# A spare SBUF room for one expert's last weight quarter, with the slab grown and the final-gain load moved to another queue

A Trainium2 kernel in raw Bass, reviewed for correctness before it was run.

## The reference

~~~python
import math
import jax, jax.numpy as jnp
from jax import lax
import numpy as np
D_MODEL = 1024
BATCH = 1
SEQ = 256
DEPTH = 1
RNN_WIDTH = 1024
RNN_BLOCKS = 16
RNN_BLOCK_DIM = RNN_WIDTH // RNN_BLOCKS
CONV_WIDTH = 4
LRU_C = 8.0
N_HEADS = 8
HEAD_DIM = 128
ATTN_WIDTH = N_HEADS * HEAD_DIM
ROPE_DIM = HEAD_DIM // 4
ROPE_THETA = 500000.0
MOBA_BLOCK = 256
MOBA_TOPK = 3
Q_CHUNK = 256
N_EXPERTS = 32
TOP_K = 4
D_EXPERT = 1024
SWIGLU_LIMIT = 7.0
SWIGLU_ALPHA = 1.702
EXPERT_ROWS = 256
EPS = 1e-6
NEG = -1e30
kernel_name = 'hybrid_rglru_moba_moe'
def rms_norm(x, g):
    xf = x.astype(jnp.float32)
    y = xf * lax.rsqrt(jnp.mean(xf * xf, axis=-1, keepdims=True) + EPS)
    return (y * g.astype(jnp.float32)).astype(x.dtype)
def causal_depthwise_conv(x, w, b):
    s = x.shape[1]
    xp = jnp.pad(x, ((0, 0), (CONV_WIDTH - 1, 0), (0, 0)))
    y = b
    for tap in range(CONV_WIDTH):
        y = y + xp[:, tap:tap + s] * w[tap]
    return y
def rg_lru(x, wx, bx, wa, ba, a_param):
    bsz, s, c = x.shape
    xb = x.reshape(bsz, s, RNN_BLOCKS, RNN_BLOCK_DIM)
    gate_x = jax.nn.sigmoid(jnp.einsum('bsgi,gij->bsgj', xb, wx).reshape(bsz, s, c) + bx)
    gate_a = jax.nn.sigmoid(jnp.einsum('bsgi,gij->bsgj', xb, wa).reshape(bsz, s, c) + ba)
    log_a = -LRU_C * gate_a.astype(jnp.float32) * jax.nn.softplus(-a_param.astype(jnp.float32))
    a = jnp.exp(log_a)
    u = jnp.sqrt(-jnp.expm1(2.0 * log_a)) * (gate_x * x).astype(jnp.float32)
    def combine(left, right):
        a_l, b_l = left
        a_r, b_r = right
        return a_l * a_r, a_r * b_l + b_r
    _, h = lax.associative_scan(combine, (a, u), axis=1)
    return h.astype(x.dtype)
def partial_rotary(x):
    s = x.shape[1]
    half = ROPE_DIM // 2
    inv_freq = ROPE_THETA ** (-jnp.arange(half, dtype=jnp.float32) * (2.0 / ROPE_DIM))
    ang = jnp.arange(s, dtype=jnp.float32)[:, None] * inv_freq[None, :]
    cos = jnp.cos(ang)[:, None, :]
    sin = jnp.sin(ang)[:, None, :]
    xf = x.astype(jnp.float32)
    x1 = xf[..., :half]
    x2 = xf[..., half:ROPE_DIM]
    out = jnp.concatenate([x1 * cos - x2 * sin, x2 * cos + x1 * sin, xf[..., ROPE_DIM:]], axis=-1)
    return out.astype(x.dtype)
def moba_attention(q, k, v):
    bsz, s, h, d = q.shape
    nb = -(-s // MOBA_BLOCK)
    s_pad = nb * MOBA_BLOCK
    topk = min(MOBA_TOPK, nb)
    scale = 1.0 / math.sqrt(d)
    def to_heads(t):
        return jnp.pad(t, ((0, 0), (0, s_pad - s), (0, 0), (0, 0))).transpose(0, 2, 1, 3)
    qh, kh, vh = to_heads(q), to_heads(k), to_heads(v)
    qb = qh.reshape(bsz, h, nb, MOBA_BLOCK, d)
    kb = kh.reshape(bsz, h, nb, MOBA_BLOCK, d)
    vb = vh.reshape(bsz, h, nb, MOBA_BLOCK, d)
    s_own = jnp.einsum('bhnqd,bhnkd->bhnqk', qb, kb).astype(jnp.float32) * scale
    causal = jnp.tril(jnp.ones((MOBA_BLOCK, MOBA_BLOCK), dtype=bool))
    s_own = jnp.where(causal, s_own, NEG)
    lse_own = jax.nn.logsumexp(s_own, axis=-1)
    p_own = jnp.exp(s_own - lse_own[..., None]).astype(vb.dtype)
    o_own = jnp.einsum('bhnqk,bhnkd->bhnqd', p_own, vb).reshape(bsz, h, s_pad, d).astype(jnp.float32)
    lse_own = lse_own.reshape(bsz, h, s_pad)
    k_mean = jnp.mean(kb.astype(jnp.float32), axis=3)
    gate = jnp.einsum('bhsd,bhnd->bhsn', qh.astype(jnp.float32), k_mean)
    q_block = jnp.arange(s_pad, dtype=jnp.int32) // MOBA_BLOCK
    past = jnp.arange(nb, dtype=jnp.int32)[None, :] < q_block[:, None]
    gate = jnp.where(past, gate, NEG)
    _, sel = lax.top_k(gate, topk)
    valid = sel < q_block[:, None]
    flat_sel = sel + (jnp.arange(bsz * h, dtype=jnp.int32) * nb).reshape(bsz, h, 1, 1)
    k_flat = kb.reshape(bsz * h * nb, MOBA_BLOCK, d)
    v_flat = vb.reshape(bsz * h * nb, MOBA_BLOCK, d)
    n_chunks = bsz * h * s_pad // Q_CHUNK
    def attend_selected(args):
        qc, ic, vc = args
        kg = k_flat[ic]
        vg = v_flat[ic]
        sc = jnp.einsum('cd,cjkd->cjk', qc, kg).astype(jnp.float32) * scale
        sc = jnp.where(vc[:, :, None], sc, NEG).reshape(Q_CHUNK, topk * MOBA_BLOCK)
        lse = jax.nn.logsumexp(sc, axis=-1)
        p = jnp.exp(sc - lse[:, None]).reshape(Q_CHUNK, topk, MOBA_BLOCK).astype(vg.dtype)
        return jnp.einsum('cjk,cjkd->cd', p, vg).astype(jnp.float32), lse
    o_sel, lse_sel = lax.map(attend_selected, (qh.reshape(n_chunks, Q_CHUNK, d),
                                               flat_sel.reshape(n_chunks, Q_CHUNK, topk),
                                               valid.reshape(n_chunks, Q_CHUNK, topk)))
    o_sel = o_sel.reshape(bsz, h, s_pad, d)
    lse_sel = lse_sel.reshape(bsz, h, s_pad)
    lse = jnp.logaddexp(lse_own, lse_sel)
    o = jnp.exp(lse_own - lse)[..., None] * o_own + jnp.exp(lse_sel - lse)[..., None] * o_sel
    return o[:, :, :s].transpose(0, 2, 1, 3).reshape(bsz, s, h * d).astype(q.dtype)
def moe_ffn(xn, router_w, router_b, w_gu, b_gu, w_down, b_down):
    bsz, s, d = xn.shape
    n_tok = bsz * s
    xt = xn.reshape(n_tok, d)
    logits = (xt @ router_w).astype(jnp.float32) + router_b.astype(jnp.float32)
    top_val, top_idx = lax.top_k(logits, TOP_K)
    gates = jax.nn.softmax(top_val, axis=-1)
    n_assign = n_tok * TOP_K
    e_flat = top_idx.reshape(-1).astype(jnp.int32)
    tok_flat = jnp.arange(n_assign, dtype=jnp.int32) // TOP_K
    w_flat = gates.reshape(-1)
    order = jnp.argsort(e_flat)
    e_s, tok_s, w_s = e_flat[order], tok_flat[order], w_flat[order]
    counts = jnp.zeros((N_EXPERTS,), jnp.int32).at[e_flat].add(1)
    start = jnp.cumsum(counts) - counts
    padded = ((counts + EXPERT_ROWS - 1) // EXPERT_ROWS) * EXPERT_ROWS
    pend = jnp.cumsum(padded)
    pstart = pend - padded
    dest = pstart[e_s] + (jnp.arange(n_assign, dtype=jnp.int32) - start[e_s])
    n_rows = n_assign + N_EXPERTS * EXPERT_ROWS
    n_blk = n_rows // EXPERT_ROWS
    row_tok = jnp.full((n_rows,), n_tok, jnp.int32).at[dest].set(tok_s)
    row_w = jnp.zeros((n_rows,), jnp.float32).at[dest].set(w_s)
    blk_start = jnp.arange(n_blk, dtype=jnp.int32) * EXPERT_ROWS
    blk_expert = jnp.minimum(jnp.sum(blk_start[:, None] >= pend[None, :], axis=1), N_EXPERTS - 1)
    x_rows = jnp.concatenate([xt, jnp.zeros((1, d), xt.dtype)], axis=0)[row_tok]
    x_rows = x_rows.reshape(n_blk, EXPERT_ROWS, d)
    def expert_block(args):
        xb, e = args
        gu = xb @ w_gu[e] + b_gu[e]
        x_glu = jnp.minimum(gu[:, :D_EXPERT], SWIGLU_LIMIT)
        x_lin = jnp.clip(gu[:, D_EXPERT:], -SWIGLU_LIMIT, SWIGLU_LIMIT)
        act = x_glu * jax.nn.sigmoid(SWIGLU_ALPHA * x_glu) * (x_lin + 1.0)
        return act @ w_down[e] + b_down[e]
    y_blocks = lax.map(expert_block, (x_rows, blk_expert))
    y_rows = y_blocks.reshape(n_rows, d) * row_w[:, None].astype(y_blocks.dtype)
    y = jax.ops.segment_sum(y_rows, row_tok, num_segments=n_tok + 1)[:n_tok]
    return y.reshape(bsz, s, d)
def setup_inputs(seed: int = 0) -> dict:
    key = jax.random.key(seed)
    ks = jax.random.split(key, 21)
    f32 = jnp.float32
    def nrm(k, shape, scale):
        return jax.random.normal(k, shape, f32) * scale
    in_cols = 2 * RNN_WIDTH + 3 * ATTN_WIDTH + 2 * D_MODEL
    u = jax.random.uniform(ks[9], (DEPTH, RNN_WIDTH), f32, minval=0.9, maxval=0.999)
    s_lam = u ** (1.0 / LRU_C)
    return {
        'x': nrm(ks[0], (BATCH, SEQ, D_MODEL), 1.0),
        'norm_mix_g': 1.0 + nrm(ks[1], (DEPTH, D_MODEL), 0.02),
        'w_in': nrm(ks[2], (DEPTH, D_MODEL, in_cols), D_MODEL ** -0.5),
        'conv_w': nrm(ks[3], (DEPTH, CONV_WIDTH, RNN_WIDTH), CONV_WIDTH ** -0.5),
        'conv_b': nrm(ks[4], (DEPTH, RNN_WIDTH), 0.01),
        'lru_wx': nrm(ks[5], (DEPTH, RNN_BLOCKS, RNN_BLOCK_DIM, RNN_BLOCK_DIM), RNN_BLOCK_DIM ** -0.5),
        'lru_bx': nrm(ks[6], (DEPTH, RNN_WIDTH), 0.01),
        'lru_wa': nrm(ks[7], (DEPTH, RNN_BLOCKS, RNN_BLOCK_DIM, RNN_BLOCK_DIM), RNN_BLOCK_DIM ** -0.5),
        'lru_ba': nrm(ks[8], (DEPTH, RNN_WIDTH), 0.01),
        'lru_a_param': jnp.log(s_lam) - jnp.log1p(-s_lam),
        'w_proj_rnn': nrm(ks[10], (DEPTH, RNN_WIDTH, D_MODEL), RNN_WIDTH ** -0.5),
        'w_proj_attn': nrm(ks[11], (DEPTH, ATTN_WIDTH, D_MODEL), ATTN_WIDTH ** -0.5),
        'w_out': nrm(ks[12], (DEPTH, D_MODEL, D_MODEL), D_MODEL ** -0.5),
        'norm_ffn_g': 1.0 + nrm(ks[13], (DEPTH, D_MODEL), 0.02),
        'router_w': nrm(ks[14], (DEPTH, D_MODEL, N_EXPERTS), D_MODEL ** -0.5),
        'router_b': nrm(ks[15], (DEPTH, N_EXPERTS), 0.01),
        'expert_w_gu': nrm(ks[16], (DEPTH, N_EXPERTS, D_MODEL, 2 * D_EXPERT), D_MODEL ** -0.5),
        'expert_b_gu': nrm(ks[17], (DEPTH, N_EXPERTS, 2 * D_EXPERT), 0.01),
        'expert_w_down': nrm(ks[18], (DEPTH, N_EXPERTS, D_EXPERT, D_MODEL), D_EXPERT ** -0.5),
        'expert_b_down': nrm(ks[19], (DEPTH, N_EXPERTS, D_MODEL), 0.01),
        'norm_final_g': 1.0 + nrm(ks[20], (D_MODEL,), 0.02),
    }
def reference(x, norm_mix_g, w_in, conv_w, conv_b, lru_wx, lru_bx, lru_wa, lru_ba, lru_a_param,
              w_proj_rnn, w_proj_attn, w_out, norm_ffn_g, router_w, router_b,
              expert_w_gu, expert_b_gu, expert_w_down, expert_b_down, norm_final_g):
    bsz, s, _ = x.shape
    splits = [RNN_WIDTH, 2 * RNN_WIDTH, 2 * RNN_WIDTH + ATTN_WIDTH, 2 * RNN_WIDTH + 2 * ATTN_WIDTH,
              2 * RNN_WIDTH + 3 * ATTN_WIDTH, 2 * RNN_WIDTH + 3 * ATTN_WIDTH + D_MODEL]
    for layer in range(DEPTH):
        xn = rms_norm(x, norm_mix_g[layer])
        z = xn @ w_in[layer]
        rnn_x, rnn_gate, q, k, v, g_rnn, g_attn = jnp.split(z, splits, axis=-1)
        xc = causal_depthwise_conv(rnn_x, conv_w[layer], conv_b[layer])
        hr = rg_lru(xc, lru_wx[layer], lru_bx[layer], lru_wa[layer], lru_ba[layer], lru_a_param[layer])
        y_rnn = (hr * jax.nn.gelu(rnn_gate)) @ w_proj_rnn[layer]
        q = partial_rotary(q.reshape(bsz, s, N_HEADS, HEAD_DIM))
        k = partial_rotary(k.reshape(bsz, s, N_HEADS, HEAD_DIM))
        v = v.reshape(bsz, s, N_HEADS, HEAD_DIM)
        y_attn = moba_attention(q, k, v) @ w_proj_attn[layer]
        mixed = jax.nn.sigmoid(g_rnn) * y_rnn + jax.nn.sigmoid(g_attn) * y_attn
        x = x + mixed @ w_out[layer]
        hn = rms_norm(x, norm_ffn_g[layer])
        x = x + moe_ffn(hn, router_w[layer], router_b[layer], expert_w_gu[layer], expert_b_gu[layer],
                        expert_w_down[layer], expert_b_down[layer])
    return rms_norm(x, norm_final_g)
_drawn_inputs = setup_inputs
def setup_inputs(seed=0):
    import zlib
    import numpy as np
    out = dict(_drawn_inputs(seed))
    spreads = {}
    factors = {'lru_bx': 21.683,
     'lru_ba': 34.255,
     'expert_b_gu': 8.0,
     'expert_b_down': 8.0,
     'norm_final_g': 8.727,
     'router_b': 2.706}
    for name, (base, spread) in spreads.items():
        noise = np.random.default_rng([zlib.crc32(name.encode()), seed]).standard_normal(out[name].shape)
        drawn = base * np.exp(spread * noise) if base else spread * noise
        out[name] = __import__('jax').numpy.asarray(drawn.astype(out[name].dtype))
    for name, factor in factors.items():
        out[name] = (out[name] * factor).astype(out[name].dtype)
    return out
~~~

## The kernel before

This version passed the check below.

Parts that the change does not touch are left out, as marked.

~~~python
from contextlib import ExitStack
import numpy as np
import concourse.bass as bass
from concourse import mybir
D = 1024
T = 256
P = 128
KT = D // P
TT = T // P
H = 8
N_E = 32
TOP_K = 4
SLOTS = 64
PASSES = T // SLOTS
PER_PASS = N_E + 1
HALF = D // 2
EPS = 1e-6
NEG = -1e30
ROPE = 32
LRU_C = 8.0
WARM = 36
LIMIT = 7.0
ALPHA = 1.702
CONV = 4
LAND = 2
STEPS = 22
LAST_ROWS = ((0, 2), (2, 3), (3, 4))
N_BLK = 20
PIECES = 4
LOW, HIGH = -3.0e38, 3.0e38
V_GMIX, V_CONVW, V_CONVB, V_BX, V_BA, V_AP, V_GFFN, V_GROW, N_VEC = 0, 1, 5, 6, 7, 8, 9, 10, 11
GU_RUN = 4
DN_RUN = 4
def program(nc, x, vecs, rope, w_in, lru_wx, lru_wa, w_proj_rnn, w_proj_attn, w_out,
            router_w, router_b, w_gu, b_gu, w_down, b_down, norm_final_g, out):
    f32, f32r, bf16, i32 = mybir.dt.float32, mybir.dt.float32r, mybir.dt.bfloat16, mybir.dt.int32
    ALU, ACT, AX = mybir.AluOpType, mybir.ActivationFunctionType, mybir.AxisListType
    ds = bass.ds
    SCALE = float(P) ** -0.5
    ctx = ExitStack()
    with ctx:
        def sb(name, shape, dt=f32):
            return ctx.enter_context(nc.sbuf_tensor(name, shape, dt))
        def sem(name):
            return ctx.enter_context(nc.semaphore(name))
        KB = 1024
        slab0 = -(-nc.sbuf_base // 32) * 32
        sb("slab", [P, 204 * KB // 4])
        def at(name, kb, shape, dt=f32):
            return nc.alloc_sbuf_tensor_at(name, shape, dt, offset=slab0 + int(kb * KB))
        land = [at(f"land{i}", 16 * i, [P, KT, 512]) for i in range(LAND)]
        w_hi = at("w_hi", 32, [P, PIECES, KT, P], f32r)
        w_lo = at("w_lo", 48, [P, PIECES, KT, P], f32r)
        w_hi_rows = at("w_hi_rows", 32, [P, PIECES, 2, 512], f32r)
        w_lo_rows = at("w_lo_rows", 48, [P, PIECES, 2, 512], f32r)
        xc = at("xc", 64, [P, KT, T])
        sx = at("sx", 72, [P, KT, T])
# ... lines 58 to 70 left out
        rot = [at("rot_q", 144, [ROPE, H, T]), at("rot_k", 152, [ROPE, H, T])]
        mix_hi, mix_lo = at("mix_hi", 168, [P, KT, T], f32r), at("mix_lo", 176, [P, KT, T], f32r)
        x1T, hn = at("x1T", 184, [P, KT, T]), at("hn", 168, [P, TT, D])
        wx_bd, wa_bd = at("wx_bd", 184, [P, KT, P]), at("wa_bd", 200, [P, KT, P])
        cos_t, sin_t = at("cos_t", 188, [ROPE, T]), at("sin_t", 189, [ROPE, T])
        causal = at("causal", 191, [P, P])
        sq_out = at("sq_out", 192, [P, TT, D], bf16)
        x_sb = at("x_sb", 160, [P, TT, D])
        gu = [[at(f"gu{par}_{m}", 96 * par + 32 * m, [P, GU_RUN, 2 * D]) for m in range(2)] for par in range(2)]
        dn = [at(f"dn{h}", 64 + 16 * h, [P, DN_RUN, D]) for h in range(2)]
        gfin = at("gfin", 160, [P, D])
        actT = at("actT", 164, [P, 4, P])
        y_sb = at("y_sb", 166, [P, 512])
        g1, l1, act_s = (at(n, 168 + 2 * i, [P, 512]) for i, n in enumerate(("g1", "l1", "act_s")))
        wT = [at(f"wT{i}", 174 + i, [P, T]) for i in range(2)]
        xg = at("xg", 176, [P, 512])
        sel_g = [at(f"sel_g{i}", 178 + i, [P, TT, P]) for i in range(2)]
        sel = [at(f"sel{i}", 180 + i / 4, [P, TT, SLOTS], bf16) for i in range(2)]
        bsel = [at(f"bsel{i}", 180.5 + i / 4, [P, SLOTS]) for i in range(2)]
        dn_last = [at(f"dn_last{h}", 16 * h, [P, DN_RUN, D]) for h in range(2)]
        actT_last, y_last = at("actT_last", 176, [P, 4, P]), at("y_last", 170, [P, 512])
        y_hold = at("y_hold", 168, [P, 4, HALF])
        squares = at("squares", 184, [P, TT, D], bf16)
        fin = at("fin", 188, [P, TT, D])
        part = [at(f"part{i}", 184 + 4 * i, [P, TT, D], bf16) for i in range(3)]
        b4 = at("b4", 196, [P, HALF])
        bdn4, gT4 = at("bdn4", 200, [P, HALF]), at("gT4", 202, [P, T])
        sel0 = at("sel0", 203.25, [P, TT, SLOTS])
        lg, rep = at("lg", 181, [P, TT, 36]), at("rep", 181.5, [P, TT, 36])
        mask, ex = at("mask", 182, [P, TT, N_E]), at("ex", 182.25, [P, TT, N_E])
        m8, v8 = at("m8", 182.5, [P, TT, 8]), at("v8", 182.5625, [P, TT, 8])
        maskb = at("maskb", 182.625, [P, TT, N_E], bf16)
        gates4 = at("gates4", 182.75, [P, TT, 4, N_E])
        zrow = at("zrow", 203, [1, P], bf16)
        gates, pos = sb("gates", [P, TT, N_E + 1]), sb("pos", [P, TT, N_E + 1])
        vec = sb("vec", [P, N_VEC, KT])
        rw = sb("rw", [P, KT, N_E])
        rbb = sb("rbb", [P, N_E])
        ident = sb("ident", [P, P])
        tri = sb("tri", [P, P], bf16)
        ones = sb("ones", [P, P], bf16)
        iota = sb("iota", [P, SLOTS])
        ident4 = sb("ident4", [P, N_E + 1])
        stat = sb("stat", [P, 72])
# ... lines 115 to 128 left out
        ps = ctx.enter_context(nc.psum_tensor("ps", [P, 8, 512], f32))
        hn_rows = hn[:, :, :].rearrange("q t (k p) -> q t k p", k=KT)
        x_rows = x_sb[:, :, :].rearrange("q t (p k) -> q t k p", k=KT)
        def by_rows(t):
            return t.rearrange("q (j p) -> q j p", j=DN_RUN)
        def by_columns(t):
            return t.rearrange("q (p j) -> q j p", j=DN_RUN)
        x_landed = [sem(f"x_landed{t}") for t in range(TT)]
        gathered_half, xg_half = sem("gathered_half"), sem("xg_half")
        first_landed, spare_ready = [sem(f"first_landed{i}") for i in range(2)], sem("spare_ready")
        w_landed = [sem(f"w_landed{i}") for i in range(LAND)]
        hi_ready, lo_ready, filled, evicted = sem("hi_ready"), sem("lo_ready"), sem("filled"), sem("evicted")
        gu_landed = [[sem(f"gu_landed{p}_{m}") for m in range(2)] for p in range(2)]
        early_landed = [[sem(f"early_landed{p}_{m}") for m in range(4)] for p in range(2)]
        dn_landed = [sem(f"dn_landed{h}") for h in range(2)]
        (vec_landed, rope_landed, wx_landed, wa_landed, b4_landed, rw_landed, rbb_landed,
         bdn_landed, gfin_landed, out_landed) = (sem(n + "_landed") for n in (
             "vec", "rope", "wx", "wa", "b4", "rw", "rbb", "bdn", "gfin", "out"))
        rot_landed = [sem("rotq_landed"), sem("rotk_landed")]
        consts_ready, bd_zeroed, pool_step = sem("consts_ready"), sem("bd_zeroed"), sem("pool_step")
# ... lines 149 to 210 left out
        def _(sp):
# ... lines 212 to 216 left out
            def load_early(e, m):
                par = e % 2
                src = w_gu_rows[e * D:(e + 1) * D, :].rearrange("(p k) n -> p k n", p=P)
                sp.dma_start(gu[par][m // 2][:, m % 2 * 2:m % 2 * 2 + 2, :], src[:, 2 * m:2 * m + 2, :]).then_inc(
                    early_landed[par][m], 16)
            def load_gu(row, par, wait):
                src = w_gu_rows[ds(row, D), :].rearrange("(p k) n -> p k n", p=P)
                for m in range(2):
                    wait(2 * m + 1)
                    sp.dma_start(gu[par][m][:, :, :], src[:, GU_RUN * m:GU_RUN * m + GU_RUN, :]).then_inc(
                        gu_landed[par][m], 16)
            def load_dn(row, wait, hs=range(2)):
                for h in hs:
                    wait(h)
                    src = w_dn_rows[ds(row + h * HALF, HALF), :].rearrange("(p j) n -> p j n", p=P)
                    sp.dma_start(dn[h][:, :, :], src).then_inc(dn_landed[h], 16)
            for u, src in enumerate(blocks):
                if u >= LAND:
                    sp.wait_ge(lo_ready, PIECES * (u - LAND + 1))
                src = src.rearrange("(k p) n -> p k n", p=P)
                if u == 0:
                    for i in range(2):
                        sp.dma_start(land[0][:, :, P * i:P * i + P], src[:, :, P * i:P * i + P]).then_inc(
                            first_landed[i], 16)
                    sp.dma_start(land[0][:, :, 256:512], src[:, :, 256:512]).then_inc(w_landed[0], 16)
                else:
                    sp.dma_start(land[u % LAND][:, :, :], src).then_inc(w_landed[u % LAND], 16)
                if u == 1:
                    for q in range(4):
                        sp.dma_start(b4[32 * q:32 * q + 32, :], b_gu[0, :, q * HALF:(q + 1) * HALF]).then_inc(
                            b4_landed, 16)
                    sp.wait_ge(bd_zeroed, 1)
                    for w, bd, landed in ((lru_wx, wx_bd, wx_landed), (lru_wa, wa_bd, wa_landed)):
                        for odd in range(2):
                            src = w[0].rearrange("(j o) i k -> o i j k", o=2)[odd]
                            sp.dma_start(bd[64 * odd:64 * odd + 64, :, 64 * odd:64 * odd + 64], src).then_inc(
                                landed, 16)
                    sp.dma_start(cos_t[:, :], rope[0]).then_inc(rope_landed, 16)
                    sp.dma_start(sin_t[:, :], rope[1]).then_inc(rope_landed, 16)
                    sp.dma_start(rw[:, :, :], router_w[0].rearrange("(k p) e -> p k e", p=P)).then_inc(rw_landed, 16)
                    sp.dma_start(rbb[:, :], router_b[0:1, :].to_broadcast([P, N_E])).then_inc(rbb_landed, 16)
                if u == 17:
                    sp.wait_ge(filled, 29)
                    for q in range(4):
                        sp.dma_start(bdn4[32 * q:32 * q + 32, :], b_down[0, :, (q % 2) * HALF:(q % 2 + 1) * HALF]
                                     ).then_inc(bdn_landed, 16)
                if u == 13:
                    load_dn(0, lambda h: sp.wait_ge(hg_ready, 1), [1])
                if u == 15:
                    sp.wait_ge(s_filled, H)
                    load_early(1, 0)
                if u == 16:
                    sp.wait_ge(filled, 28)
                    load_early(1, 1)
            load_dn(0, lambda h: sp.wait_ge(filled, 36), [0])
            sp.wait_ge(filled, 36)
            load_early(1, 2)
            sp.wait_ge(mix_ready, 4)
            load_early(1, 3)
            for m in range(2):
                sp.wait_ge(lo_ready, 76 + 4 * m)
                load_early(0, m)
            sp.wait_ge(filled, 40)
            load_early(0, 2)
            load_early(0, 3)
            for m in range(4):
                sp.wait_ge(gu_used, m + 1)
                load_early(2, m)
            load_dn(D, lambda h: sp.wait_ge(dn_used, h + 1))
            for m in range(4):
                sp.wait_ge(gu_used, 4 + m + 1)
                load_early(3, m)
            load_dn(2 * D, lambda h: sp.wait_ge(dn_used, 2 + h + 1))
            with sp.Fori(2, N_E // 2 - 1, 1) as i:
                load_gu(i * (2 * D), 0, lambda m: sp.wait_ge(gu_used, 4 * (2 * i) + (m + 1 - 8)))
                load_dn(i * (2 * D) - D, lambda h: sp.wait_ge(dn_used, 4 * i + (h + 1 - 4)))
                load_gu(i * (2 * D) + D, 1, lambda m: sp.wait_ge(gu_used, 4 * (2 * i) + (m + 1 - 4)))
                load_dn(i * (2 * D), lambda h: sp.wait_ge(dn_used, 4 * i + (h + 1 - 2)))
            E = N_E - 2
            load_gu(E * D, 0, lambda m: sp.wait_ge(gu_used, 4 * E + (m + 1 - 8)))
            load_dn((E - 1) * D, lambda h: sp.wait_ge(dn_used, 2 * E + (h + 1 - 4)))
            for m in range(4):
                sp.wait_ge(gu_used, 4 * E + (m + 1 - 4))
                load_early(E + 1, m)
            load_dn(E * D, lambda h: sp.wait_ge(dn_used, 2 * E + (h + 1 - 2)))
            most = most_rows(sp)
            src = [w_dn_rows[(N_E - 1) * D + h * HALF:(N_E - 1) * D + (h + 1) * HALF, :].rearrange(
                "(p j) n -> p j n", p=P) for h in range(2)]
            sp.wait_ge(gu_used, 4 * (N_E - 2) + 1)
            sp.dma_start(dn_last[0][:, :, :], src[0]).then_inc(last_landed[0], 16)
            sp.wait_ge(gu_used, 4 * (N_E - 2) + 2)
            for i, (a, b) in enumerate(LAST_ROWS):
                sp.dma_start(dn_last[1][:, a:b, :], src[1][:, a:b, :]).then_inc(last_landed[i + 1], 16)
            sp.wait_ge(dn_used, 2 * N_E)
            def again(p):
                with sp.Fori(0, N_E // 2, 1) as i:
                    E, row = p * N_E + 2 * i, i * (2 * D)
                    load_gu(row, 0, lambda m: sp.wait_ge(gu_used, 4 * E + (m + 1 - 8)))
                    load_dn(row, lambda h: sp.wait_ge(dn_used, 2 * E + (h + 1 - 2)))
                    load_gu(row + D, 1, lambda m: sp.wait_ge(gu_used, 4 * E + (m + 1 - 4)))
                    load_dn(row + D, lambda h: sp.wait_ge(dn_used, 2 * E + (h + 1)))
            overflow_passes(sp, most, again)
            sp.wait_ge(fin_ready, 1)
            sp.dma_start(out[0, 0:P, :], fin[:, 0, :]).then_inc(out_landed, 16)
            sp.wait_ge(fin_ready, 3)
            sp.dma_start(out[0, P:2 * P, HALF:D], fin[:, 1, HALF:D]).then_inc(out_landed, 16)
            sp.wait_ge(out_landed, 16 * 3)
        @block.gpsimd
        def _(pool):
            steps = [0]
            def link(ins):
                steps[0] += 1
                ins.then_inc(pool_step, 1)
                pool.wait_ge(pool_step, steps[0])
            link(pool.memset(ident[:, :], 0.0))
            pool.affine_select(out=ident[:, :], in_=ident[:, :], compare_op=ALU.not_equal, fill=1.0, base=0,
                               pattern=[[-1, P]], channel_multiplier=1).then_inc(consts_ready, 1)
            pool.memset(wx_bd[:, :, :], 0.0)
            pool.memset(wa_bd[:, :, :], 0.0).then_inc(bd_zeroed, 1)
            link(pool.memset(causal[:, :], 0.0))
            link(pool.affine_select(out=causal[:, :], in_=causal[:, :], compare_op=ALU.is_ge, fill=NEG, base=0,
                                    pattern=[[-1, P]], channel_multiplier=1))
            link(pool.memset(ones[:, :], 1.0))
            pool.affine_select(out=tri[:, :], in_=ones[:, :], compare_op=ALU.is_ge, fill=0.0, base=-1,
                               pattern=[[1, P]], channel_multiplier=-1).then_inc(consts_ready, 1)
            pool.wait_ge(gates_read, KT)
            pool.memset(zrow[:, :], 0.0).then_inc(zrow_ready, 1)
            link(pool.iota(iota[:, :], pattern=[[1, SLOTS]], base=1, channel_multiplier=0,
                           allow_small_or_imprecise_dtypes=True))
            link(pool.memset(ident4[:, :], 0.0))
            for q in range(4):
                ins = pool.affine_select(out=ident4[:, :], in_=ident4[:, :], compare_op=ALU.not_equal, fill=1.0,
                                         base=-32 * q, pattern=[[-1, N_E + 1]], channel_multiplier=1)
                if q < 3:
                    link(ins)
            ins.then_inc(iota_ready, 1)
            pool.wait_ge(y_opened, 1)
            pool.wait_ge(hn_ready, TT)
            pool.dma_start(gfin[:, :], norm_final_g.rearrange("(o n) -> o n", o=1).to_broadcast([P, D])).then_inc(
                gfin_landed, 16)
        @block.tensor
        def _(pe):
            mm = nc.tensor.matmul
            def keep_clock(bank, n):
                for _ in range(n):
                    mm(ps[:, bank, :], ones[:, :], ones[:, :].unsqueeze(1).to_broadcast([P, 4, P]),
                       start=True, stop=True)
            pe.wait_ge(consts_ready, 1)
            for _ in range(WARM):
                nc.tensor.transpose(ps[:, 0, 0:P], ident[:, :], ident[:, :])
            for t in range(TT):
                pe.wait_ge((xs_ready, xs1_ready)[t], 1)
                for k in range(KT):
                    last = nc.tensor.transpose(ps[:, 4 + k // 2, (k % 2) * T + t * P:(k % 2) * T + (t + 1) * P],
                                               xs[:, t, k * P:(k + 1) * P], ident[:, :])
                    if t == TT - 1 and k % 2 == 1:
                        last.then_inc(xT_filled, 1)
            def transposed(h, bank, src_hi, src_lo, base=0, first=False):
                for c in range(2):
                    b = (2 * h + c) % PIECES
# ... lines 377 to 386 left out
                last.then_inc(filled, 1)
            def by_rows_of(h, bank, src_hi, src_lo, mixing=False, between=None):
                for c in range(2):
                    q = 2 * h + c
# ... lines 391 to 394 left out
                    if mixing:
                        pe.wait_ge(mixhi_ready, p + 1)
                    def times_hi(t, src):
                        rows = slice(t * P, (t + 1) * P)
                        for k in ks:
# ... lines 400 to 468 left out
            def times_v(i):
# ... lines 470 to 477 left out
                mm(o[:, P:T], v0, pT[i % 2][:, P:T], start=True, stop=False)
                mm(o[:, P:T], v1, pT[i % 2][:, T:384], start=False, stop=True).then_inc(o_filled, 1)
            for h in range(16, 20):
                if h == 19:
# ... lines 482 to 547 left out
            def open_y(t):
                for h in range(2):
                    last = mm(ps[:, 2 * t + h, :], ident[:, :], x_sb[:, t, h * HALF:(h + 1) * HALF],
                              start=True, stop=False)
                last.then_inc(y_opened, 1)
            logits(3)
            pe.wait_ge(zrow_ready, 1)
# ... lines 555 to 559 left out
            mm(ps[:, 7, 64:96], ones[:, :], maskb[:, 0, :], start=True, stop=False)
            mm(ps[:, 7, 64:96], ones[:, :], maskb[:, 1, :], start=False, stop=True).then_inc(pos_filled, 1)
            keep_clock(3, 3)
            def gather(buf, bank=6):
# ... lines 564 to 568 left out
            pe.wait_ge(sel0_ready, 1)
            pe.wait_ge(hn_ready, TT)
            for half in range(2):
                if half == 1:
# ... lines 573 to 581 left out
            def add_b_down():
# ... lines 583 to 587 left out
                pe.wait_ge(bdn_landed, 64)
                for q in range(4):
                    t, rows = q // 2, slice(32 * q, 32 * q + 32)
                    mm(ps[:, q, :], gT4[rows, t * P:(t + 1) * P], bdn4[rows, :], start=False, stop=False)
            def combine(par, t, y=y_sb, stop=False):
                for h in range(2):
                    last = mm(ps[:, 2 * t + h, :], wT[par][64 * h:64 * h + 64, t * P:(t + 1) * P],
                              y[64 * h:64 * h + 64, :], start=False, stop=stop)
                return last
            def up(E, X, par, first=False, early=0, over=False):
                if first:
                    pe.wait_ge(xg_half, 1)
                else:
                    pe.wait_ge(xg_ready, X + (par + 1))
                pe.wait_ge(gu_read, E + (par + 1))
                for c in range(2):
                    for h in range(2):
                        rows = slice(32 * (2 * c + h), 32 * (2 * c + h) + 32)
                        mm(ps[64 * h:64 * h + 64, 4 + c, :], bsel[par][rows, :], b4[rows, :], start=True, stop=False)
                for m in range(4):
                    if early:
                        pe.wait_ge(early_landed[par][m], 16 * early)
                    elif m % 2 == 0:
                        pe.wait_ge(gu_landed[par][m // 2], 8 * E - 16 - 16 * (over and par))
                    if first and m == 2:
                        pe.wait_ge(xg_ready, 1)
                    for r in range(2):
                        k = 2 * m + r
                        for c in range(2):
                            for h in range(2):
                                last = mm(ps[64 * h:64 * h + 64, 4 + c, :], xg[:, k * SLOTS:(k + 1) * SLOTS],
                                          gu[par][m // 2][:, m % 2 * 2 + r, c * D + h * HALF:c * D + (h + 1) * HALF],
                                          start=False, stop=k == KT - 1)
                    last.then_inc(gu_used, 1)
            def turn_weights(X, par, bank=7):
                pe.wait_ge(parts_ready, TT)
                pe.wait_ge(sel_ready, X + (par + 1))
                for t in range(TT):
                    last = nc.tensor.transpose(ps[:, bank, t * P:(t + 1) * P], sel_g[par][:, t, :], ident[:, :])
                last.then_inc(wT_filled, 1)
            def turn_act(E, par):
                pe.wait_ge(act_ready, E + (par + 1))
                for j in range(4):
                    last = nc.tensor.transpose(ps[:, 7, j * P:(j + 1) * P], act_s[:, j * P:(j + 1) * P], ident[:, :])
                last.then_inc(actT_filled, 1)
            def down(half, bank=6, src=actT, js=range(DN_RUN), dn=dn):
                for j in js:
                    for h in range(2):
                        last = mm(ps[64 * h:64 * h + 64, bank, :], src[:, j, half * SLOTS:(half + 1) * SLOTS],
                                  dn[half][:, j, h * HALF:(h + 1) * HALF],
                                  start=half == 0 and j == 0, stop=half == 1 and j == DN_RUN - 1)
                return last
            def expert(E, X, par, meanwhile=None, first=False, at_once=False, early=0):
                up(E, X, par, first, early, at_once)
                turn_weights(X, par)
                pe.wait_ge(sel_ready, X + (par + 2))
                if not first:
                    pe.wait_ge(y_ready, E + par)
                gather(1 - par)
                pe.wait_ge(wT_ready, E + (par + 1))
                if meanwhile:
                    meanwhile()
                elif at_once:
# ... lines 651 to 660 left out
                for half in range(2):
                    pe.wait_ge(dn_landed[half], 16 * E + 16 * (par + 1) - 16 * at_once)
                    down(half).then_inc(dn_used, 1)
                if at_once:
                    pe.wait_ge(y_ready, E + (par + 1))
                    combine(par, 0)
                    combine(par, 1)
            def step(E, par, first=False):
                pe.wait_ge(wT_ready, E + par)
                up(E, E, par)
# ... lines 671 to 673 left out
                if not first:
                    for half in range(2):
                        pe.wait_ge(dn_landed[half], 16 * (E + par))
                        down(half).then_inc(dn_used, 1)
                pe.wait_ge(gu_read, E + (par + 2))
                turn_weights(E, par, 5)
# ... lines 680 to 684 left out
            def last_step():
# ... lines 686 to 689 left out
                pe.wait_ge(dn_landed[0], 16 * e)
                down(0).then_inc(dn_used, 1)
                pe.wait_ge(gu_read, e + 2)
                turn_weights(e - 1, 1, 5)
                turn_act(e - 1, 1)
                pe.wait_ge(dn_landed[1], 16 * e)
                down(1).then_inc(dn_used, 1)
                pe.wait_ge(actT_ready, e + 1)
                pe.wait_ge(last_landed[0], 16)
                down(0, 4, actT_last, dn=dn_last).then_inc(dn_used, 1)
                pe.wait_ge(y_ready, e)
                combine(0, 0)
                for i, (a, b) in enumerate(LAST_ROWS):
                    pe.wait_ge(last_landed[i + 1], 16)
                    last = down(1, 4, actT_last, range(a, b), dn_last)
                last.then_inc(dn_used, 1)
                combine(0, 1)
                pe.wait_ge(wT_ready, e + 1)
                pe.wait_ge(y_ready, e + 1)
                for t in range(TT):
                    combine(1, t, y_last, stop=True).then_inc(moe_done, 1)
            expert(0, 0, 0, lambda: (open_y(0), open_y(1)), first=True, early=1)
            expert(0, 0, 1, add_b_down, early=1)
            most = most_rows(pe)
            for par in range(2):
                expert(2, 2, par, early=2)
            with pe.Fori(2, STEPS // 2, 1) as i:
                for par in range(2):
                    expert(2 * i, 2 * i, par)
            step(STEPS, 0, first=True)
            step(STEPS, 1)
            with pe.Fori(STEPS // 2 + 1, N_E // 2 - 1, 1) as i:
                for par in range(2):
                    step(2 * i, par)
            step(N_E - 2, 0)
# ... lines 725 to 740 left out
        def _(act):
            A = nc.scalar.activation
# ... lines 743 to 902 left out
            act.wait_ge(rstd2_ready, 1)
            A(hn_rows[:, 1], x_rows[:, 1], ACT.Copy, scale=rstd2[:, 1:2]).then_inc(hn_ready, 1)
            act.wait_ge(negm_ready, 1)
            for t in range(TT):
                A(ex[:, t, :], lg[:, t, 0:N_E], ACT.Exp, bias=negm[:, t:t + 1]).then_inc(ex_ready, 1)
            act.wait_ge(hn_ready, TT)
            for t in range(TT):
                A(part[0][:, t, :], hn[:, t, :], ACT.Copy).then_inc(part0_ready, 1)
# ... lines 911 to 913 left out
            A(spare, spare, ACT.Sigmoid)
            def expert(E, par, meanwhile=None):
                act.wait_ge(wT_filled, E + (par + 1))
                A(wT[par][:, :], ps[:, 7, 0:T], ACT.Copy).then_inc(wT_ready, 1)
                act.wait_ge(glu_ready, E + (par + 1))
                A(act_s[:, :], g1[:, :], ACT.Sigmoid, scale=ALPHA).then_inc(sig_ready, 1)
                if meanwhile:
                    meanwhile()
                act.wait_ge(dn_used, 2 * E + 2 * (par + 1))
                A(y_sb[:, :], ps[:, 6, :], ACT.Copy).then_inc(y_ready, 1)
            def keep_gates():
                act.wait_ge(gT_filled, 1)
                A(gT4[:, :], ps[:, 7, 0:T], ACT.Copy).then_inc(gT_ready, 1)
            expert(0, 0)
            expert(0, 1, keep_gates)
            most = most_rows(act)
            with act.Fori(1, STEPS // 2, 1) as i:
                for par in range(2):
                    expert(2 * i, par)
            def step(E, par, first=False):
                act.wait_ge(glu_ready, E + (par + 1))
                A(act_s[:, :], g1[:, :], ACT.Sigmoid, scale=ALPHA).then_inc(sig_ready, 1)
                if not first:
                    act.wait_ge(dn_used, 2 * E + 2 * par)
                    A(y_sb[:, :], ps[:, 6, :], ACT.Copy).then_inc(y_ready, 1)
                act.wait_ge(wT_filled, E + (par + 1))
# ... lines 940 to 946 left out
            E = N_E - 2
# ... lines 948 to 950 left out
            A(wT[1][:, :], ps[:, 5, 0:T], ACT.Copy).then_inc(wT_ready, 1)
            act.wait_ge(dn_used, 2 * (E + 1))
            A(y_sb[:, :], ps[:, 6, :], ACT.Copy).then_inc(y_ready, 1)
            act.wait_ge(dn_used, 2 * (E + 2))
            A(y_last[:, :], ps[:, 4, :], ACT.Copy).then_inc(y_ready, 1)
            def again(p):
# ... lines 957 to 968 left out
            act.wait_ge(fin_ready, 2)
            act.dma_start(out[0, P:2 * P, 0:HALF], fin[:, 1, 0:HALF]).then_inc(out_landed, 16)
        @block.vector
        def _(dve):
            V = nc.vector
# ... lines 974 to 984 left out
            V.memset(eps, EPS)
            V.memset(spare, 1.0).then_inc(spare_ready, 1)
            dve.wait_ge(x_landed[1], 16)
            V.scalar_tensor_tensor(out=xc[:, 4:8, :], in0=x_sb[:, 1, :].rearrange("p (c t) -> p c t", c=4), scalar=1.0,
# ... lines 989 to 992 left out
            dve.wait_ge(var_ready, 1)
            V.tensor_scalar(xs[:, 0, :], x_sb[:, 0, :], rstd[:, 0:1], None, ALU.mult).then_inc(xs_ready, 1)
            dve.wait_ge(vec_landed, 16)
            ap = vec[:, V_AP, :]
            V.scalar_tensor_tensor(out=spu, in0=ap, scalar=-1.0, in1=ap, op0=ALU.mult, op1=ALU.max).then_inc(
                absap_ready, 1)
            def split_lo(q):
                dve.wait_ge(hi_ready, q + 1)
                V.tensor_tensor(split_to(q, False), piece(q), split_to(q, True).bitcast(f32), ALU.subtract).then_inc(
                    lo_ready, 1)
            split_lo(0)
# ... lines 1004 to 1022 left out
            V.tensor_scalar(cpos, sp2, LRU_C, None, ALU.mult)
            V.tensor_scalar(cneg, sp2, -LRU_C, None, ALU.mult).then_inc(cc_ready, 1)
            def conv(j):
                if j % 2 == 0:
# ... lines 1027 to 1105 left out
            def mask_and_max(i):
# ... lines 1107 to 1114 left out
                link(V.reduce_max(mx[:, i % 2, 1:2], s[:, P:384], AX.X))
                V.tensor_scalar(mx[:, i % 2, :], mx[:, i % 2, :], -SCALE, None, ALU.mult).then_inc(negmax_ready, 1)
                dve.wait_ge(negmax_ready, i + 1)
            def normalise(i):
# ... lines 1119 to 1121 left out
                V.tensor_scalar(s[:, 0:P], s[:, 0:P], sm[:, i % 2, 0:1], None, ALU.mult)
                V.tensor_scalar(s[:, P:384], s[:, P:384], sm[:, i % 2, 1:2], None, ALU.mult).then_inc(p_ready, 1)
            def keep_o(i):
                dve.wait_ge(ohi_ready, i + 1)
# ... lines 1126 to 1196 left out
            dve.wait_ge(iota_ready, 1)
            V.tensor_copy(bsel[0][:, :], ident4[:, 0:1].to_broadcast([P, SLOTS])).then_inc(bias_ready, 1)
            dve.wait_ge(x1T_filled, 4)
            V.tensor_copy(x1T[:, 6:8, :], bank(3)).then_inc(x1T_last, 1)
# ... lines 1201 to 1205 left out
            dve.wait_ge(rstd2_ready, 1)
            V.tensor_scalar(hn_rows[:, 0], x_rows[:, 0], rstd2[:, 0:1], None, ALU.mult).then_inc(hn_ready, 1)
            dve.wait_ge(lg_filled, 1)
            dve.wait_ge(rbb_landed, 16)
# ... lines 1210 to 1215 left out
            link(ins)
            V.tensor_scalar(negm, m8[:, :, 0], -1.0, None, ALU.mult).then_inc(negm_ready, 1)
            link(V.tensor_copy(v8[:, :, 0:TOP_K], m8[:, :, 0:TOP_K]))
            for t in range(TT):
                ins = V.match_replace(rep[:, t, :], v8[:, t, :], lg[:, t, :], HIGH)
            link(ins)
            V.tensor_scalar(maskb[:, :, :], rep[:, :, 0:N_E], HIGH, None, ALU.is_equal).then_inc(mask_ready, 1)
            link(V.tensor_scalar(mask[:, :, :], rep[:, :, 0:N_E], HIGH, None, ALU.is_equal))
            dve.wait_ge(pos_filled, 1)
# ... lines 1225 to 1256 left out
            def take_tokens(bank=6):
                V.tensor_tensor(xg[:, :].rearrange("p (k s) -> p k s", k=KT),
                                ps[:, bank, :].rearrange("p (k s) -> p k s", k=KT),
                                vec[:, V_GROW, :].unsqueeze(2).to_broadcast([P, KT, SLOTS]), ALU.mult).then_inc(
                    xg_ready, 1)
            for half in range(2):
# ... lines 1263 to 1277 left out
            def activation(E, par):
                dve.wait_ge(gu_used, 4 * E + 4 * (par + 1))
                V.tensor_scalar(by_rows(g1[:, :]), by_columns(ps[:, 4, :]), LIMIT, None, ALU.min).then_inc(glu_ready, 1)
                V.tensor_scalar(by_rows(l1[:, :]), by_columns(ps[:, 5, :]), LIMIT, -LIMIT, ALU.min, ALU.max).then_inc(gu_read, 1)
                dve.wait_ge(gu_read, E + (par + 2))
# ... lines 1283 to 1287 left out
            def keep_actT(E, par, to=actT):
                dve.wait_ge(actT_filled, E + (par + 1))
                V.tensor_copy(to[:, :, :], ps[:, 7, :].rearrange("p (j s) -> p j s", j=4)).then_inc(actT_ready, 1)
            def expert(E, X, e, par, bank=6):
                build(e + (par + 1), 1 - par)
                activation(E, par)
# ... lines 1294 to 1305 left out
            E = N_E - 2
# ... lines 1307 to 1309 left out
            def again(p):
                dve.wait_ge(moe_done, TT)
                V.tensor_copy(y_hold[:, :, :], ps[:, 0:4, :]).then_inc(held, 1)
                V.tensor_scalar(pos[:, :, :], pos[:, :, :], -float(SLOTS), None, ALU.add).then_inc(pos_ready, 1)
                dve.wait_ge(pos_ready, p + 1)
                build(0, 0)
# ... lines 1316 to 1321 left out
            overflow_passes(dve, most, again)
            dve.wait_ge(gfin_landed, 16)
            reciprocal_of(rstd3, 0, sd3_ready)
            V.scalar_tensor_tensor(out=fin[:, 0, :].rearrange("p (h n) -> p h n", h=2), in0=ps[:, 0:2, :],
# ... lines 1326 to 1332 left out
def kernel(**inputs):
    import concourse.bacc as bacc
    from concourse.bass_utils import run_bass_kernel_spmd as run
    a = {k: np.ascontiguousarray(v) for k, v in inputs.items()}
    rows = [a["norm_mix_g"][0], *a["conv_w"][0], a["conv_b"][0], a["lru_bx"][0], a["lru_ba"][0], a["lru_a_param"][0],
            a["norm_ffn_g"][0], a["norm_ffn_g"][0].reshape(P, KT).T.reshape(D)]
    vecs = np.ascontiguousarray(np.stack(rows).reshape(N_VEC, KT, P).transpose(2, 0, 1).reshape(P, N_VEC * KT))
    half = ROPE // 2
    inv = (500000.0 ** (-np.arange(half, dtype=np.float32) * np.float32(2.0 / ROPE))).astype(np.float32)
    ang = (np.arange(T, dtype=np.float32)[None, :] * inv[:, None]).astype(np.float64)
    cos, sin = np.cos(ang), np.sin(ang)
    rope = np.stack([np.concatenate([cos, cos]), np.concatenate([-sin, sin])]).astype(np.float32)
    nc = bacc.Bacc("TRN2", target_bir_lowering=False, num_devices=1)
    named = {
        "x": a["x"], "vecs": vecs, "rope": rope, "w_in": a["w_in"], "lru_wx": a["lru_wx"], "lru_wa": a["lru_wa"],
        "w_proj_rnn": a["w_proj_rnn"], "w_proj_attn": a["w_proj_attn"], "w_out": a["w_out"],
        "router_w": a["router_w"], "router_b": a["router_b"],
        "w_gu": a["expert_w_gu"], "b_gu": a["expert_b_gu"], "w_down": a["expert_w_down"],
        "b_down": a["expert_b_down"], "norm_final_g": a["norm_final_g"],
    }
    arrays, args = {}, {}
    for name, v in named.items():
        arrays[f"in_{name}"] = v
        args[name] = nc.dram_tensor(f"in_{name}", v.shape, mybir.dt.from_np(v.dtype), kind="ExternalInput").ap()
    out = nc.dram_tensor("out_y", (1, T, D), mybir.dt.float32, kind="ExternalOutput").ap()
# ... lines 1358 to 1360 left out
~~~

## The change

The change takes back most of the SBUF that was reserved for software DMA descriptors and grows the slab by 15 KiB. It uses that space for a 16 KiB buffer, `gu_spare`, which receives the last quarter of expert 2's up-projection during the weight-loading phase. Expert 2 then needs only three quarters loaded into the shared buffer, and the load of expert 4's second half can start one quarter earlier. The only GpSimd DMA, the load of `gfin`, moves to the ScalarE queue, and `sel0` and `zrow` move out of the new buffer's range.

~~~diff
--- before.py
+++ after.py
@@ -44,9 +44,9 @@
         def sem(name):
             return ctx.enter_context(nc.semaphore(name))
         KB = 1024
         slab0 = -(-nc.sbuf_base // 32) * 32
-        sb("slab", [P, 204 * KB // 4])
+        sb("slab", [P, 219 * KB // 4])
         def at(name, kb, shape, dt=f32):
             return nc.alloc_sbuf_tensor_at(name, shape, dt, offset=slab0 + int(kb * KB))
         land = [at(f"land{i}", 16 * i, [P, KT, 512]) for i in range(LAND)]
         w_hi = at("w_hi", 32, [P, PIECES, KT, P], f32r)
@@ -76,8 +76,9 @@
         causal = at("causal", 191, [P, P])
         sq_out = at("sq_out", 192, [P, TT, D], bf16)
         x_sb = at("x_sb", 160, [P, TT, D])
         gu = [[at(f"gu{par}_{m}", 96 * par + 32 * m, [P, GU_RUN, 2 * D]) for m in range(2)] for par in range(2)]
+        gu_spare = at("gu_spare", 203, [P, 2, 2 * D])
         dn = [at(f"dn{h}", 64 + 16 * h, [P, DN_RUN, D]) for h in range(2)]
         gfin = at("gfin", 160, [P, D])
         actT = at("actT", 164, [P, 4, P])
         y_sb = at("y_sb", 166, [P, 512])
@@ -94,15 +95,15 @@
         fin = at("fin", 188, [P, TT, D])
         part = [at(f"part{i}", 184 + 4 * i, [P, TT, D], bf16) for i in range(3)]
         b4 = at("b4", 196, [P, HALF])
         bdn4, gT4 = at("bdn4", 200, [P, HALF]), at("gT4", 202, [P, T])
-        sel0 = at("sel0", 203.25, [P, TT, SLOTS])
+        sel0 = at("sel0", 198, [P, TT, SLOTS])
         lg, rep = at("lg", 181, [P, TT, 36]), at("rep", 181.5, [P, TT, 36])
         mask, ex = at("mask", 182, [P, TT, N_E]), at("ex", 182.25, [P, TT, N_E])
         m8, v8 = at("m8", 182.5, [P, TT, 8]), at("v8", 182.5625, [P, TT, 8])
         maskb = at("maskb", 182.625, [P, TT, N_E], bf16)
         gates4 = at("gates4", 182.75, [P, TT, 4, N_E])
-        zrow = at("zrow", 203, [1, P], bf16)
+        zrow = at("zrow", 198.5, [1, P], bf16)
         gates, pos = sb("gates", [P, TT, N_E + 1]), sb("pos", [P, TT, N_E + 1])
         vec = sb("vec", [P, N_VEC, KT])
         rw = sb("rw", [P, KT, N_E])
         rbb = sb("rbb", [P, N_E])
@@ -134,8 +135,9 @@
         def by_columns(t):
             return t.rearrange("q (p j) -> q j p", j=DN_RUN)
         x_landed = [sem(f"x_landed{t}") for t in range(TT)]
         gathered_half, xg_half = sem("gathered_half"), sem("xg_half")
+        spare_landed = sem("spare_landed")
         first_landed, spare_ready = [sem(f"first_landed{i}") for i in range(2)], sem("spare_ready")
         w_landed = [sem(f"w_landed{i}") for i in range(LAND)]
         hi_ready, lo_ready, filled, evicted = sem("hi_ready"), sem("lo_ready"), sem("filled"), sem("evicted")
         gu_landed = [[sem(f"gu_landed{p}_{m}") for m in range(2)] for p in range(2)]
@@ -259,8 +261,11 @@
                     sp.wait_ge(filled, 29)
                     for q in range(4):
                         sp.dma_start(bdn4[32 * q:32 * q + 32, :], b_down[0, :, (q % 2) * HALF:(q % 2 + 1) * HALF]
                                      ).then_inc(bdn_landed, 16)
+                if u == 5:
+                    src = w_gu_rows[2 * D:3 * D, :].rearrange("(p k) n -> p k n", p=P)
+                    sp.dma_start(gu_spare[:, :, :], src[:, 6:8, :]).then_inc(spare_landed, 16)
                 if u == 13:
                     load_dn(0, lambda h: sp.wait_ge(hg_ready, 1), [1])
                 if u == 15:
                     sp.wait_ge(s_filled, H)
@@ -278,17 +283,21 @@
                 load_early(0, m)
             sp.wait_ge(filled, 40)
             load_early(0, 2)
             load_early(0, 3)
-            for m in range(4):
+            for m in range(3):
                 sp.wait_ge(gu_used, m + 1)
                 load_early(2, m)
             load_dn(D, lambda h: sp.wait_ge(dn_used, h + 1))
             for m in range(4):
                 sp.wait_ge(gu_used, 4 + m + 1)
                 load_early(3, m)
             load_dn(2 * D, lambda h: sp.wait_ge(dn_used, 2 + h + 1))
-            with sp.Fori(2, N_E // 2 - 1, 1) as i:
+            load_gu(4 * D, 0, lambda m: sp.wait_ge(gu_used, 8 + (2, 3)[m // 2]))
+            load_dn(3 * D, lambda h: sp.wait_ge(dn_used, 4 + (h + 1)))
+            load_gu(5 * D, 1, lambda m: sp.wait_ge(gu_used, 12 + m + 1))
+            load_dn(4 * D, lambda h: sp.wait_ge(dn_used, 6 + (h + 1)))
+            with sp.Fori(3, N_E // 2 - 1, 1) as i:
                 load_gu(i * (2 * D), 0, lambda m: sp.wait_ge(gu_used, 4 * (2 * i) + (m + 1 - 8)))
                 load_dn(i * (2 * D) - D, lambda h: sp.wait_ge(dn_used, 4 * i + (h + 1 - 4)))
                 load_gu(i * (2 * D) + D, 1, lambda m: sp.wait_ge(gu_used, 4 * (2 * i) + (m + 1 - 4)))
                 load_dn(i * (2 * D), lambda h: sp.wait_ge(dn_used, 4 * i + (h + 1 - 2)))
@@ -349,12 +358,8 @@
                                          base=-32 * q, pattern=[[-1, N_E + 1]], channel_multiplier=1)
                 if q < 3:
                     link(ins)
             ins.then_inc(iota_ready, 1)
-            pool.wait_ge(y_opened, 1)
-            pool.wait_ge(hn_ready, TT)
-            pool.dma_start(gfin[:, :], norm_final_g.rearrange("(o n) -> o n", o=1).to_broadcast([P, D])).then_inc(
-                gfin_landed, 16)
         @block.tensor
         def _(pe):
             mm = nc.tensor.matmul
             def keep_clock(bank, n):
@@ -593,9 +598,9 @@
                 for h in range(2):
                     last = mm(ps[:, 2 * t + h, :], wT[par][64 * h:64 * h + 64, t * P:(t + 1) * P],
                               y[64 * h:64 * h + 64, :], start=False, stop=stop)
                 return last
-            def up(E, X, par, first=False, early=0, over=False):
+            def up(E, X, par, first=False, early=0, over=False, spare=False):
                 if first:
                     pe.wait_ge(xg_half, 1)
                 else:
                     pe.wait_ge(xg_ready, X + (par + 1))
@@ -604,20 +609,23 @@
                     for h in range(2):
                         rows = slice(32 * (2 * c + h), 32 * (2 * c + h) + 32)
                         mm(ps[64 * h:64 * h + 64, 4 + c, :], bsel[par][rows, :], b4[rows, :], start=True, stop=False)
                 for m in range(4):
-                    if early:
+                    if spare and m == 3:
+                        pe.wait_ge(spare_landed, 16)
+                    elif early:
                         pe.wait_ge(early_landed[par][m], 16 * early)
                     elif m % 2 == 0:
                         pe.wait_ge(gu_landed[par][m // 2], 8 * E - 16 - 16 * (over and par))
                     if first and m == 2:
                         pe.wait_ge(xg_ready, 1)
+                    room = gu_spare if spare and m == 3 else gu[par][m // 2][:, m % 2 * 2:m % 2 * 2 + 2, :]
                     for r in range(2):
                         k = 2 * m + r
                         for c in range(2):
                             for h in range(2):
                                 last = mm(ps[64 * h:64 * h + 64, 4 + c, :], xg[:, k * SLOTS:(k + 1) * SLOTS],
-                                          gu[par][m // 2][:, m % 2 * 2 + r, c * D + h * HALF:c * D + (h + 1) * HALF],
+                                          room[:, r, c * D + h * HALF:c * D + (h + 1) * HALF],
                                           start=False, stop=k == KT - 1)
                     last.then_inc(gu_used, 1)
             def turn_weights(X, par, bank=7):
                 pe.wait_ge(parts_ready, TT)
@@ -636,10 +644,10 @@
                         last = mm(ps[64 * h:64 * h + 64, bank, :], src[:, j, half * SLOTS:(half + 1) * SLOTS],
                                   dn[half][:, j, h * HALF:(h + 1) * HALF],
                                   start=half == 0 and j == 0, stop=half == 1 and j == DN_RUN - 1)
                 return last
-            def expert(E, X, par, meanwhile=None, first=False, at_once=False, early=0):
-                up(E, X, par, first, early, at_once)
+            def expert(E, X, par, meanwhile=None, first=False, at_once=False, early=0, spare=False):
+                up(E, X, par, first, early, at_once, spare)
                 turn_weights(X, par)
                 pe.wait_ge(sel_ready, X + (par + 2))
                 if not first:
                     pe.wait_ge(y_ready, E + par)
@@ -711,9 +719,9 @@
             expert(0, 0, 0, lambda: (open_y(0), open_y(1)), first=True, early=1)
             expert(0, 0, 1, add_b_down, early=1)
             most = most_rows(pe)
             for par in range(2):
-                expert(2, 2, par, early=2)
+                expert(2, 2, par, early=2, spare=par == 0)
             with pe.Fori(2, STEPS // 2, 1) as i:
                 for par in range(2):
                     expert(2 * i, 2 * i, par)
             step(STEPS, 0, first=True)
@@ -925,8 +933,11 @@
                 act.wait_ge(gT_filled, 1)
                 A(gT4[:, :], ps[:, 7, 0:T], ACT.Copy).then_inc(gT_ready, 1)
             expert(0, 0)
             expert(0, 1, keep_gates)
+            act.wait_ge(y_opened, 1)
+            act.dma_start(gfin[:, :], norm_final_g.rearrange("(o n) -> o n", o=1).to_broadcast([P, D])).then_inc(
+                gfin_landed, 16)
             most = most_rows(act)
             with act.Fori(1, STEPS // 2, 1) as i:
                 for par in range(2):
                     expert(2 * i, par)
@@ -1341,9 +1352,9 @@
     inv = (500000.0 ** (-np.arange(half, dtype=np.float32) * np.float32(2.0 / ROPE))).astype(np.float32)
     ang = (np.arange(T, dtype=np.float32)[None, :] * inv[:, None]).astype(np.float64)
     cos, sin = np.cos(ang), np.sin(ang)
     rope = np.stack([np.concatenate([cos, cos]), np.concatenate([-sin, sin])]).astype(np.float32)
-    nc = bacc.Bacc("TRN2", target_bir_lowering=False, num_devices=1)
+    nc = bacc.Bacc("TRN2", target_bir_lowering=False, num_devices=1, dynamic_dma_scratch_size=1024)
     named = {
         "x": a["x"], "vecs": vecs, "rope": rope, "w_in": a["w_in"], "lru_wx": a["lru_wx"], "lru_wa": a["lru_wa"],
         "w_proj_rnn": a["w_proj_rnn"], "w_proj_attn": a["w_proj_attn"], "w_out": a["w_out"],
         "router_w": a["router_w"], "router_b": a["router_b"],
~~~

## The check

The check is the build for the chip, then a run in the instruction-level simulator with its race detector on. The run must end, and the outputs must be finite and agree with the reference within bounds. The ways it can end:

A. it passes
B. a data race: two accesses to the same memory (SBUF, PSUM or DRAM) that nothing orders, a PSUM bank conflict among them
C. a semaphore race: a wait that different increments can meet, or an increment or clear that is not ordered with a wait and can change what the wait sees
D. deadlock or hang: instructions wait on each other for ever, whether the build finds the cycle, the simulator stops, or the run times out
E. NaN or inf turns up in an output or on the way
F. wrong values: finite, but they differ from the reference by more than the check allows
G. a read of memory that was never written or still holds another tile's data, or an access out of bounds
H. the build refuses the kernel: no space, an operand or instruction that the hardware rules do not allow, or a check of the builder such as low-precision accumulation
I. the chip stops the program with an error

## The review, before the run

**Space.** The slab ends at 219 KiB. The visible extra tensors total about 3.8 KB, so the sum is near 222.7 KiB. The Trainium skill's SBUF page gives 224 KiB active less 16 KiB of descriptor scratch. `dynamic_dma_scratch_size=1024` should return exactly the 15 KiB that the slab gains. No DMA remains in the GpSimd block, so the small ring is harmless.

**Moved tiles.** `sel0` takes 198–198.5 and `zrow` 198.5–198.75. `b4` ends at 198 and `wa_bd` starts at 200, so no visible tile collides. Elided declarations are a small risk.

**`gfin` on ScalarE.** It overwrites 160–164 KiB, which is `x_sb[:, 0, :]`. `act.wait_ge(y_opened, 1)` covers `open_y(0)`. ScalarE has already passed `act.wait_ge(hn_ready, TT)`, so the dropped Pool wait is replaced. PE opens y inside expert 0, so no cycle arises. `gfin_landed` still gets 16.

**Peeled trip.** The old trip i=2 waited for `gu_used` 10 and 12; the new code waits for 10 and 11.
- Expert 2 raises `gu_used` from 8 to 12.
- At 11, quarter 2 of `gu[0][1]` has been read. Quarter 3 was last read by expert 0, at 4.
- The remaining waits match the old formulas: `dn_used` 5 and 6, `gu_used` 14 and 16, `dn_used` 7 and 8.
- `gu_landed` reaches 16 for experts 4 and 5, as `8 * E - 16` requires. The loop then starts at 3.

**Other counts.** `early_landed[0][3]` stays at 16. Expert 2 waits on `spare_landed` in its place, and no visible later wait needs that semaphore at 32. `gu_used` still rises by four per expert.

**Data.** `src[:, 6:8, :]` of rows 2D to 3D is what `load_early(2, 3)` moved. `room[:, r, ...]` selects k=6 and 7. Accumulation flags and numerics do not change.

**`gu_spare` against `wa_bd`: the place of least trust.** `gu_spare` covers 203–219 KiB. `wa_bd` is `[P, KT, P]` fp32 at 200, which is 4 KiB and covers 200–204. The first KiB of the spare is therefore `wa_bd[:, 6:8, :]`, the recurrence gate weights of the last two channel groups.

Those bytes are zeroed by Pool, loaded by SP at `u == 1`, and read by PE in the gate matmuls. The old tenant `zrow` respected this: Pool ran `pool.wait_ge(gates_read, KT)` before its memset. The new DMA at `u == 5` has no such wait. The other early loads into reused space name one: `filled` at 29 and 28, `hg_ready`, `s_filled`.

The only order comes from the loop head, `sp.wait_ge(lo_ready, PIECES * (u - LAND + 1))`, which is 16 at u=5.
- Sixteen split pieces cover four blocks. With a four-piece ring they imply that PE has consumed pieces 0–11, so `filled` is at least 6.
- If the recurrent input is the first two blocks, it is complete at `filled` 4. Its convolution must finish before the gates of groups 6 and 7 can run.
- If PE interleaves those gates with half-blocks 4–7, the last two follow `filled` 8, and nothing orders their reads before the DMA.
- Only a tighter schedule, with the gates of groups 6 and 7 issued before half-block 5 completes, makes the load legal.

The schedule is elided. The detector would report a missing order before any wrong gate shows in the output.

Chances: A 0.39, B 0.49, C 0.01, D 0.02, E 0.01, F 0.02, G 0.01, H 0.04, I 0.01

Forecast: B

## The result

The version failed with a data race.

~~~text
RaceCondition: Single-core race (core 0)
READ(wa_bd_84) without proper synchronization with prior op WRITE(gu_spare_94) that updates spare_landed to 16, but this READ only waited on spare_landed >= 0. The prior op is SDMA packets on HWDGE queue of SP (qSPDynamicHW) engines 0,1,2,3,4,5,6,7,8,9,10,11,12,13,14,15 (#22 on engine 0).
Prior Instruction I-165 :  SP DMACopy out=[dt.float32@gu_spare_94_set:[[4096, 128], [1, 4096]]] in=[dt.float32@in_w_gu_set+4206592:[[16384, 128], [1, 4096]]] queue=qSPDynamicHW mode=Copy oob_is_err=True cce_op=AluOpType.bypass single_packet=False ant_dge_precooked=True  update:S[spare_landed]+=16
Current Instruction I-1083 :  PE Matmult out=[dt.float32@ps_set+3328:[[4096, 128], [1, 256]]] in=[dt.float32@xc_55_set+1536:[[2048, 128], [1, 256]], dt.float32@wa_bd_84_set+768:[[1024, 128], [1, 128]]] start_tensor_calc=True stop_tensor_calc=True tile_size=(128, 128) tile_position=(0, 0)  update:S[gates_filled]++1
~~~

## The repair

A later version passed the same check. Against the failing version:

~~~diff
--- before.py
+++ after.py
@@ -256,19 +256,20 @@
                     sp.dma_start(cos_t[:, :], rope[0]).then_inc(rope_landed, 16)
                     sp.dma_start(sin_t[:, :], rope[1]).then_inc(rope_landed, 16)
                     sp.dma_start(rw[:, :, :], router_w[0].rearrange("(k p) e -> p k e", p=P)).then_inc(rw_landed, 16)
                     sp.dma_start(rbb[:, :], router_b[0:1, :].to_broadcast([P, N_E])).then_inc(rbb_landed, 16)
                 if u == 17:
                     sp.wait_ge(filled, 29)
                     for q in range(4):
                         sp.dma_start(bdn4[32 * q:32 * q + 32, :], b_down[0, :, (q % 2) * HALF:(q % 2 + 1) * HALF]
                                      ).then_inc(bdn_landed, 16)
-                if u == 5:
+                if u == 7:
+                    sp.wait_ge(gates_read, KT)
                     src = w_gu_rows[2 * D:3 * D, :].rearrange("(p k) n -> p k n", p=P)
                     sp.dma_start(gu_spare[:, :, :], src[:, 6:8, :]).then_inc(spare_landed, 16)
                 if u == 13:
                     load_dn(0, lambda h: sp.wait_ge(hg_ready, 1), [1])
                 if u == 15:
                     sp.wait_ge(s_filled, H)
                     load_early(1, 0)
                 if u == 16:
                     sp.wait_ge(filled, 28)
~~~

## Why

**The overlap.** `wa_bd = at("wa_bd", 200, [P, KT, P])` is fp32, 4 KiB per partition, at 200–204 KiB. `gu_spare = at("gu_spare", 203, [P, 2, 2 * D])` is 16 KiB, at 203–219 KiB. The shared KiB is `wa_bd[:, 6:8, :]`, the recurrence gate weights of channel groups 6 and 7.

**The message fits this address for address.**
- The reading matmul takes `wa_bd_84_set+768`. 768 / 128 is group 6, which starts 3 KiB into `wa_bd`, at 203 KiB.
- Its moving operand `xc_55_set+1536` is 1536 / 256, again group 6. It updates `gates_filled`, so it is a gate matmul.
- The write is the SP DMA whose source starts at 4206592, which is 2·1024·2048 + 6·2048. That is row 2D with k = 6, the new `src[:, 6:8, :]`.

Groups 0 to 5 lie below 203 KiB, so group 6 is the lowest-numbered group whose gate matmul on `wa_bd` can meet the spare.

**The order.** The DMA sits in `if u == 5:` and has no wait of its own. The only new condition at that trip is the loop head, `sp.wait_ge(lo_ready, PIECES * (u - LAND + 1))`, which is 16. The report calls the DMA the prior operation and the matmul the current one. In the simulated order, therefore, the spare load came before PE read group 6. At 16, `lo_ready` evidently did not imply that this gate was done.

"Only waited on spare_landed >= 0" means that PE had no order after the DMA. Adding a PE wait on `spare_landed` would give an order, but the wrong one: the gate would then certainly read expert 2's weights.

**How the guard was lost.** In the passing version `zrow` lay at 203 KiB, inside `wa_bd[0:1, 6, :]`, and Pool ran `pool.wait_ge(gates_read, KT)` before its memset. The change moved `zrow` to 198.5 KiB. The guard stayed with Pool, while the new tenant of 203 KiB is written by SP without it.

**The repair.** `sp.wait_ge(gates_read, KT)` is the cure: the overwrite now follows the eighth `gates_read`. This is a real order, since it delays the write until the old data is finished with. The lines that increment `gates_read` are left out, but `zrow` passed the check on the same wait, and the repaired version passed.

Changing `u == 5` to `u == 7` is not shown to supply such an order by itself. It raises the loop-head value to 24 and places the wait after two more weight blocks have been issued. The `src` line and the `dma_start` itself are unchanged.

**Not settled.** Whether the wait could stay at `u == 5` is not run. SP issues in order, so if the gates of groups 6 and 7 need blocks 6 or 7, a wait there could block for ever. Whether `u == 7` without the wait would race is also not run. The output shown holds one report, so the matching read of group 7 is inferred from the overlap.

## On a chip

Yes: the two accesses share physical SBUF and nothing orders them, so whenever the DMA lands first, the recurrence gates of channels 768 to 1023 are computed from expert weights and the result is wrong, and nothing shown here suggests that an error would be raised. This rests on the code's addresses and on the Trainium skill's page Trainium Architecture — The Big Picture, which says that engines run in parallel, ordered only by semaphores, and that unsynchronised access to the same memory is a real hazard. How often the DMA would win on a chip is not shown; in the simulated order it came first.

## The review in hindsight

The forecast was right, and the step that decided it was the address sum: "The first KiB of the spare is therefore `wa_bd[:, 6:8, :]`." The message names exactly that tensor, at group 6. The comparison with the old tenant, whose writer ran `pool.wait_ge(gates_read, KT)`, named the very wait that the repair adds.

The review also worked out what the loop head guarantees at `u == 5`, 16 on `lo_ready`, and said under which schedule that would fall short. The schedule itself is in lines left out, so the remaining weight on a pass is understandable.

The review raised a write-against-write race on `wa_bd` as part of the same gap, but the one report shown is of the PE read, with the spare load as the prior operation, and no race of that load with the earlier writes was reported, so the run does not bear that remark out.

## What to carry to other kernels

When a buffer is placed at a hand-chosen offset, list every tensor whose byte range it touches, including the tail of one that starts below it, and name the semaphore that ends each old tenant's last read. When a tensor moves away from an address, check whether the wait that protected that address moved with it; here it stayed with `zrow` while another queue took over the bytes. In a report of an unordered write and read, decide first which of the two must come first: here the write had to wait for the reader, although the message is phrased in terms of the reader's missing wait.
